# A change to a kernel

A Trainium2 kernel in raw Bass. Each change is traced through the code before it is run; then its result is given, and at the end why.

## The inputs

From the reference program:

~~~python
D_MODEL = 1024
BATCH = 1
SEQ = 512
DEPTH = 1
GRID_W = 64
CTX_LEN = 256
FNET_DIM = 512
FNET_GROUPS = 4
FNET_GROUP_DIM = FNET_DIM // FNET_GROUPS
HG_DIM = 512
HG_HEADS = 4
HG_HEAD_DIM = HG_DIM // HG_HEADS
HG_CHUNK = 16
D_FF = 2816
CONV_K = 3
N_MOD = 6
EPS = 1e-6
OFF_FNET = 0
OFF_Q = OFF_FNET + FNET_DIM
OFF_FF = OFF_Q + HG_DIM
OFF_FB = OFF_FF + HG_DIM
OFF_I = OFF_FB + HG_DIM
OFF_G = OFF_I + HG_DIM
OFF_GA = OFF_G + HG_DIM
OFF_GB = OFF_GA + D_MODEL
IN_DIM = OFF_GB + D_MODEL
DEPTH_2 = 2
N_MIXERS = 2
RET_HEADS = 4
RET_QK_DIM = D_MODEL // RET_HEADS
RET_V_DIM = 2 * D_MODEL // RET_HEADS
RET_CHUNK = 128
DECAY_EXP_FWD = 5.0
DECAY_EXP_BWD = 5.5
ROPE_BASE = 10000.0
CONV_WIDTH = 3
FFN_HIDDEN = -(-8 * D_MODEL // (3 * 256)) * 256
N_RET_LAYERS = (DEPTH_2 + N_MIXERS - 1) // N_MIXERS
N_CONV_LAYERS = DEPTH_2 // N_MIXERS
_drawn_inputs = setup_inputs
def setup_inputs(seed=0):
    out = dict(first_inputs(seed))
    for name, value in second_inputs(seed + 1).items():
        if name != "x":
            out[name + "_2"] = value
    return out
def setup_inputs(seed=0):
    import zlib
    import numpy as np
    out = dict(_drawn_inputs(seed))
    spreads = {}
    factors = {'ctx': 8.0,
     'c_ctx': 8.0,
     'hg_lb': 8.0,
     'hg_onorm_g': 4.394,
     'ffn_conv_b': 8.0,
     'norm_mix_2': 3.888,
     'norm_ffn_2': 6.544,
     'final_norm_2': 2.698}
    for name, (base, spread) in spreads.items():
        noise = np.random.default_rng([zlib.crc32(name.encode()), seed]).standard_normal(out[name].shape)
        drawn = base * np.exp(spread * noise) if base else spread * noise
        out[name] = jnp.asarray(drawn.astype(out[name].dtype))
    for name, factor in factors.items():
        out[name] = (out[name] * factor).astype(out[name].dtype)
    return out
~~~

## The kernel

This version passes the check below. Parts that the changes do not touch are left out, as marked.

~~~python
from contextlib import ExitStack
import numpy as np
import concourse.bass as bass
from concourse import mybir
F32 = mybir.dt.float32
F32R = mybir.dt.float32r
I32 = mybir.dt.int32
ALU = mybir.AluOpType
ACT = mybir.ActivationFunctionType
P = 128
D = 1024
KT = D // P
L, LC = 512, 256
LT, LCT = L // P, LC // P
GRID = 64
ROWS = L // GRID
FF = 2816
HT = FF // P
HEADS = 4
# ... lines 20 to 22 left out
BLK = KT * P
RING = 4
RAW = 2
AHEAD = RING - 1
# ... lines 27 to 32 left out
B_OUT = B_MERGE + 24
B_UP = B_OUT + 8
B_DOWN = B_UP + 2 * HT
B_RET = B_DOWN + HT
# ... lines 37 to 41 left out
B_SD1 = B_SW1 + 2 * HT
N_BLOCKS = B_SD1 + HT
COLS = {}
_at = 0
for _name, _n in [("c", 8), ("c_ctx", 8), ("norm1", 8), ("norm2", 8), ("final1", 8), ("lb0", 4),
                  ("lb1", 4), ("onorm", 4), ("conv", HT * 20), ("ada_b", 144), ("mix", 16),
                  ("ffn", 16), ("final2", 8), ("sconv", 24)]:
    COLS[_name] = _at
    _at += _n
N_COLS = _at
KEYS = LT + LCT
DEC_W = L + (LT - 1) * P
# ... lines 54 to 60 stand in the diff
    def plus(self, n):
        return Block(self.at + n, self.i, self.per)
    def count(self, n=0):
        return self.at + n if self.i is None else self.i * self.per + (self.at + n)
    def loads(self):
        first = 16 * (self.at // RAW + 1)
        return first if self.i is None else self.i * (16 * self.per // RAW) + first
def program(nc, wstream, ada_kn, ada_nk, x_in, ctx1_in, ctx2_in, cols_in, crow_in, ident_in, masks_in,
            dft1_in, dft2_in, rope_in, dec_in, out):
    with ExitStack() as ctx:
        def sem(name):
            return ctx.enter_context(nc.semaphore(name))
# ... lines 73 to 82 left out
        w_raw = [sb(f"w_raw{s}", [P, BLK]) for s in range(RAW)]
        w_hi = [sb(f"w_hi{s}", [P, BLK], F32R) for s in range(RING)]
        w_lo = [sb(f"w_lo{s}", [P, BLK], F32R) for s in range(RING)]
# ... lines 86 to 98 left out
        ones = sb("ones", [P, P])
# ... lines 100 to 117 left out
        std = sb("std", [P, L], F32, r_scr + 4 * KB)
# ... lines 119 to 121 left out
        for n, at in ((1, r_arena + 72 * KB), (2, r_hx + 16 * KB)):
# ... lines 123 to 166 left out
        sgate = [sb(f"sgate{s}", [P, L], F32, r_hc + (88 + 2 * s) * KB) for s in range(2)]
        hidden = [sb(f"hidden{s}", [P, L], F32, r_hc + (92 + 2 * s) * KB) for s in range(2)]
# ... lines 169 to 185 left out
        rsq = [sb(f"rsq{s}", [P, L], F32, r_scr + 2 * KB * s) for s in range(2)]
# ... lines 187 to 196 left out
        bank = [ctx.enter_context(nc.psum_tensor(f"bank{n}", [P, L], F32)) for n in range(8)]
        bx, by = bank[0:2], bank[2:4]
        bn = bank[5]
        bw = bank[6:8]
        rbanks = [by[0], by[1], bx[0], bx[1], bw[0], bw[1]]
        acc = [[bw[0], bank[4]], [bw[1], bn]]
        raw_ready = [sem(f"raw_ready{s}") for s in range(RAW)]
        hi_ready, lo_ready, block_done = sem("hi_ready"), sem("lo_ready"), sem("block_done")
        x_free, y_free = sem("x_free"), sem("y_free")
        ada_in = [sem(f"ada_in{s}") for s in range(2)]
        ada_done = sem("ada_done")
        ada_cols = sem("ada_cols")
        x_landed, ctx_landed = sem("x_landed"), sem("ctx_landed")
        cols_landed, crow_landed, ident_landed = sem("cols_landed"), sem("crow_landed"), sem("ident_landed")
        dft1_landed, dft2_landed, masks_landed = sem("dft1_landed"), sem("dft2_landed"), sem("masks_landed")
        ada0_in = [sem(f"ada0_in{k}") for k in range(KT)]
        consts, crow_silu, scol_ready = sem("consts"), sem("crow_silu"), sem("scol_ready")
        turned, ada0_mm, ada0_rows, ada0_turned, ada0_ready = (
            sem("turned"), sem("ada0_mm"), sem("ada0_rows"), sem("ada0_turned"), sem("ada0_ready"))
        mod_ready = sem("mod_ready")
        lb_ready = sem("lb_ready")
        f_ready, k_ready, v_ready = sem("f_ready"), sem("k_ready"), sem("v_ready")
        kc_level, kc_turned, kd_ready, s0_mm, s_ready = (
            sem("kc_level"), sem("kc_turned"), sem("kd_ready"), sem("s0_mm"), sem("s_ready"))
        gs_ready = sem("gs_ready")
        level_ready, level_mm, chunk_ready = sem("level_ready"), sem("level_mm"), sem("chunk_ready")
        k_gathered = sem("k_gathered")
        k_turned, kd_copied, upd_mm, upd_done = sem("k_turned"), sem("kd_copied"), sem("upd_mm"), sem("upd_done")
        o_mm, o_ready, osq_ready, osum_mm, ostd, orstd, on_ready, yb_f, yb_h, yb_l = (
            sem("o_mm"), sem("o_ready"), sem("osq_ready"), sem("osum_mm"), sem("ostd"), sem("orstd"),
            sem("on_ready"), sem("yb_f"), sem("yb_h"), sem("yb_l"))
        pq_mm, pq_ready, ya_mm, ya_f, ya_h, ya_l = (
            sem("pq_mm"), sem("pq_ready"), sem("ya_mm"), sem("ya_f"), sem("ya_h"), sem("ya_l"))
        m_f, m_h, m_l = sem("m_f"), sem("m_h"), sem("m_l")
        tap_done, silu_done, hid_f, hid_h = sem("tap_done"), sem("silu_done"), sem("hid_f"), sem("hid_h")
# ... lines 232 to 237 stand in the diff
        ro_mm, ro_done, rsum_mm, rstd_s, rstd_r = (
            sem("ro_mm"), sem("ro_done"), sem("rsum_mm"), sem("rstd_s"), sem("rstd_r"))
        ry_t, ry_f, ry_h, ry_l = sem("ry_t"), sem("ry_f"), sem("ry_h"), sem("ry_l")
        sw_h = [sem("sw_h0"), sem("sw_h1")]
        sw_l = [sem("sw_l0"), sem("sw_l1")]
        cpad_zero, cacc_step, cy_f, cy_h, cy_l = (
            sem("cpad_zero"), sem("cacc_step"), sem("cy_f"), sem("cy_h"), sem("cy_l"))
        turned_out, out_copied, out_stored = sem("turned_out"), sem("out_copied"), sem("out_stored")
        class Norm:
            def __init__(self, sems, scratch, n=0, split=0):
                (self.sq_ready, self.summed, self.mm, self.root, self.rec, self.scaled, self.hi, self.lo) = sems
                self.once, self.tiles, self.split_tiles, self.sums = n, KT * n, KT * split, (KT - 2) * n
                self.sq, self.std, self.rstd = scratch
        def norm_sems(name):
            return [sem(f"{name}_{n}") for n in ("sq", "summed", "mm", "root", "rec", "scaled", "hi", "lo")]
# ... lines 253 to 256 left out
        def split_hi(act, b):
            nb = b.plus(AHEAD)
            if nb.at >= N_BLOCKS:
                return
            act.wait_ge(raw_ready[nb.at % RAW], nb.loads())
            if nb.at >= RING:
                act.wait_ge(block_done, nb.count(1 - RING))
            nc.scalar.activation(w_hi[nb.at % RING][:], w_raw[nb.at % RAW][:], ACT.Copy).then_inc(hi_ready, 1)
        def split_lo(dve, b):
            nb = b.plus(AHEAD)
            if nb.at >= N_BLOCKS:
                return
            dve.wait_ge(hi_ready, nb.count(1))
            nc.vector.tensor_tensor(w_lo[nb.at % RING][:], w_raw[nb.at % RAW][:],
                                    w_hi[nb.at % RING][:].bitcast(F32), ALU.subtract).then_inc(lo_ready, 1)
        def ada_load(act, a, i=None, per=0):
# ... lines 273 to 275 left out
            src = ada_nk[a] if i is None else ada_nk[bass.ds(n, 1)].rearrange("o p n -> (o p) n")
            act.dma_start(ada_raw[a % 2][:], src).then_inc(ada_in[a % 2], 16)
        def ada_reduce(dve, a, row, i=None, per=0, row_c=None):
# ... lines 279 to 292 left out
            if i is None:
                dst, bcol = ada[:, a:a + 1], cols[:, bias:bias + 1]
            else:
                dst, bcol = ada[:, bass.ds(n, 1)], cols[:, bass.ds(n + (COLS["ada_b"] + 16), 1)]
# ... lines 297 to 311 left out
        def square(act, nm, j, src, n=L):
# ... lines 313 to 340 left out
        def norm_lo(dve, nm, src, n, gain, shift, dst_hi, dst_lo):
# ... lines 342 to 348 left out
            for j in range(KT):
                if j >= 2:
                    dve.wait_ge(nm.lo, nm.tiles + j - 1)
                nc.vector.scalar_tensor_tensor(out=tnorm[j % 2][:, :n], in0=src[:, j, :], scalar=gain(j),
                                               in1=nm.rstd[:, :n], op0=ALU.mult, op1=ALU.mult).then_inc(nm.scaled, 1)
# ... lines 354 to 357 left out
        def rms_dve(dve, nm, gain):
            norm_rec(dve, nm)
            dve.wait_ge(nm.rec, nm.once + 1)
            for j in range(KT):
                nc.vector.scalar_tensor_tensor(out=res[:, j, :], in0=res[:, j, :], scalar=gain(j), in1=rstd[:],
                                               op0=ALU.mult, op1=ALU.mult).then_inc(nm.lo, 1)
# ... lines 364 to 377 left out
        def decay_keys(k_of, t_in, l, t_out):
# ... lines 379 to 382 left out
            if t_out is not None:
                t = t_in.rearrange("p (b h) -> p b h", h=2)
                ins = nc.vector.tensor_tensor(t_out, t[:, :, 0], t[:, :, 1], ALU.mult)
            return ins
        def decay_queries(c, t_in, l):
            bwd, fwd = (hq[:, c, d].rearrange("p h n -> p (h n)") for d in range(2))
            nc.vector.tensor_tensor(halves(fwd, l, True), halves(fwd, l, True), half_decay(t_in, 1, l, False), ALU.mult)
            nc.vector.tensor_tensor(halves(bwd, l, False), halves(bwd, l, False), half_decay(t_in, 0, l, True), ALU.mult)
        S_ENTER_F = [s_init[:, 0]] + [hk[:, c, 0] for c in range(LT - 1)]
        S_ENTER_B = [hk[:, c + 1, 1] for c in range(LT - 1)] + [s_init[:, 1]]
        UPDATES = [(0, 0), (LT - 1, 1), (1, 0), (LT - 2, 1), (2, 0), (LT - 3, 1)]
        JX = {"turn": 0, "gates": 8, "q": 16, "merge": 28, "up": 44, "turn2": 88, "ret": 96, "sw0": 96 + 10 * HEADS}
        JX["cin"] = JX["sw0"] + HT
# ... lines 396 to 402 stand in the diff
        JY["sw1"] = JY["cout"] + 8
        JY["sd1"] = JY["sw1"] + HT
        JY["end"] = JY["sd1"] + 8
        def before(base_count, i, per):
            return base_count if i is None else i * per + base_count
        def per_head(i, m, n):
# ... lines 409 to 415 stand in the diff
            return bx[job % 2]
        def take_y(pe, job, i=None, per=0):
            if job >= 2:
                pe.wait_ge(y_free, before(job - 1, i, per))
            return by[job % 2]
        def down_jobs(first_block):
            for ct in range(KT):
                yield ct, [(Block(first_block + (ct * HT + k) // KT), (ct * HT + k) % KT, k) for k in range(HT)]
        block = ctx.enter_context(nc.Block())
        @block.sync
        def _(sp):
# ... lines 427 to 430 left out
            for k in range(KT):
                sp.dma_start(ada_w0[:, k, :], ada_kn[k]).then_inc(ada0_in[k], 16)
                if k == KT // 2:
                    for s in range(RAW):
                        sp.dma_start(w_raw[s][:], wstream[s]).then_inc(raw_ready[s], 16)
# ... lines 436 to 439 left out
            with sp.Fori(0, N_BLOCKS // RAW - 1) as i:
                for s in range(RAW):
                    n = i * RAW + (s + RAW)
                    sp.wait_ge(lo_ready, i * RAW + (s + 1))
# ... lines 444 to 457 left out
        def hidden_down_pe(pe, first_block, job0, hid_ready, ready0, beside):
            for ct, tiles in down_jobs(first_block):
                dst = take_y(pe, job0 + ct)
# ... lines 461 to 500 left out
        def square_pe(pe, first_block, jy, m_hi_, m_lo_, ready):
            for j in range(KT):
                b = Block(first_block + j)
                dst = take_y(pe, jy + j)
# ... lines 505 to 511 left out
        def values_pe(pe, b0, dsts, i=None, per=0):
# ... lines 513 to 528 left out
        def _(pe):
# ... lines 530 to 599 left out
            for c0 in (0, 2):
                for r in range(LEVELS + 1):
                    for c in (c0, c0 + 1):
# ... lines 603 to 605 left out
                        for h in range(HEADS):
                            dst = bw[c % 2][:, h * P:(h + 1) * P]
# ... lines 608 to 640 left out
            def o_pe(c):
                if c >= 2:
                    pe.wait_ge(osq_ready, c - 1)
                for h in range(HEADS):
                    dst = bw[c % 2][:, h * P:(h + 1) * P]
# ... lines 646 to 685 left out
            with pe.Fori(0, 2) as i:
                for u in range(4):
                    for kind in range(2):
                        b = Block(B_MERGE + 3 * u + kind, i, 12)
                        dst = take_x(pe, JX["merge"] + 2 * u + kind, i, 8)
                        pe.wait_ge(lo_ready, b.count(1))
# ... lines 692 to 696 left out
                    pe.wait_ge(lo_ready, b.count(1))
                    pe.wait_ge(ya_l, HEADS)
                    pe.wait_ge(yb_l, LT)
                    for br, (yh, yl) in enumerate(((ya_hi, ya_lo), (yb_hi, yb_lo))):
                        dst = take_y(pe, JY["merge"] + 2 * u + br, i, 8)
# ... lines 702 to 715 left out
            def context_pe(job):
                if job == 0:
                    pe.wait_ge(ctx2_landed, 16)
                if job < 4:
                    for j in (2 * job, 2 * job + 1):
                        dst = take_x(pe, JX["turn2"] + j)
                        for t in range(LCT):
                            ins = nc.tensor.transpose(dst[:, t * P:(t + 1) * P], ctx2_tok[:, t, j * P:(j + 1) * P], ident[:])
                        ins.then_inc(turned2, 1)
                if job == 5:
                    norm_pe(pe, nmc, LC, bank[4])
            hidden_down_pe(pe, B_DOWN, JY["down"], hid_l, 2, context_pe)
            norm_pe(pe, nf1, L, bn)
            norm_pe(pe, nmx, L, bn)
            def wo_pe(b0, jy, i, ready):
                for n in range(4):
# ... lines 732 to 738 stand in the diff
                            wh, wl = wtile(b, HEADS * u + k)
                            ins = three(dst[:], [(wh, wl, ry_hi[:, k, :], ry_lo[:, k, :])], k == 0, k == HEADS - 1)
                        ins.then_inc(wo_half if u == 0 else block_done, 1)
            def head_pe(i):
                b0, jx, jy, ob, oy = head_blocks(i)
                if i is None:
# ... lines 745 to 751 stand in the diff
                        ins = three(dst[:], [(wh, wl, hx_hi[:, k, :], hx_lo[:, k, :])], k == 0, k == KT - 1)
                    if n >= 2:
                        dc = take_x(pe, jx + n - 2, i, 10)
                        if i is None:
                            pe.wait_ge(nmc.lo, nmc.tiles + KT)
                        for k in range(KT):
                            wh, wl = wtile(b, k)
# ... lines 759 to 774 stand in the diff
                for n in range(4):
                    b = Block(b0 + ob + 8 + n, i, 16)
                    if n < 2:
                        pe.wait_ge(rv_l, per_head(i, KEYS, n + 3))
                    dst = take_x(pe, jx + 2 + n, i, 10)
                    pe.wait_ge(lo_ready, b.count(1))
                    for k in range(KT):
                        wh, wl = wtile(b, k)
                        ins = three(dst[:], [(wh, wl, hx_hi[:, k, :], hx_lo[:, k, :])], k == 0, k == KT - 1)
                    ins.then_inc(block_done, 1)
                pe.wait_ge(rv_l, per_head(i, KEYS, KEYS))
                for e in range(HEADS):
                    dst = take_x(pe, jx + 6 + e, i, 10)
                    for s in range(KEYS):
                        if e == 0:
                            pe.wait_ge(sc_l, per_head(i, KEYS, s + 1))
                        cut = slice(e * P, (e + 1) * P)
# ... lines 792 to 803 stand in the diff
            wo_pe(B_SW0 - 4, JY["sw0"] - 8, None, lambda k: HEADS * (HEADS - 1) + k)
            norm_pe(pe, nffn0, L, bn)
            swiglu_pe(pe, B_SW0, JX["sw0"], JY["sw0"], nffn0)
            hidden_down_pe(pe, B_SD0, JY["sd0"], sw_l[0], 0, none)
            norm_pe(pe, nmix1, L, bn)
            def cin_job(u, kind):
                return (Block(B_CIN + 3 * u + kind), take_x(pe, JX["cin"] + 2 * u + kind) if kind < 2 else
                        take_y(pe, JY["cin"] + u))
# ... lines 812 to 831 left out
        def swiglu_act(act, w, first_block, jx, jy, ada0_at):
            with act.Fori(0, HT // 2) as i:
                for u in range(2):
# ... lines 835 to 838 left out
                    act.wait_ge(block_done, b.count(1))
                    act.wait_ge(lo_ready, b.count(AHEAD - 1))
                    nc.scalar.activation(sw[u][:], bx[(jx + u) % 2][:], ACT.Silu).then_inc(x_free, 1)
# ... lines 842 to 844 left out
                    act.wait_ge(y_free, before(jy + u + 1, i, 2))
# ... lines 846 to 871 left out
        def _(act):
# ... lines 873 to 922 left out
            for t in range(LT + LCT):
                dst = v_x[:, t, :] if t < LT else v_c[:, t - LT, :]
# ... lines 925 to 981 left out
            for c in range(LT):
                for n in (2 * c, 2 * c + 1):
                    act.wait_ge(pq_mm, n + 1)
                    nc.scalar.activation(pq[:, n // 2, 2 * (n % 2):2 * (n % 2) + 2, :].rearrange("p g n -> p (g n)"),
                                         by[n % 2][:], ACT.Copy).then_inc(pq_ready, 1)
# ... lines 987 to 989 left out
                nc.scalar.activation(yb_hi[:, :, c * P:(c + 1) * P],
                                     yt[c % 2][:].rearrange("p (h n) -> p h n", h=HEADS), ACT.Copy).then_inc(yb_h, 1)
            for g in range(HEADS):
                act.wait_ge(ya_mm, g + 1)
                nc.scalar.activation(ya_hi[:, g, :], bw[g % 2][:], ACT.Copy).then_inc(ya_h, 1)
            act.wait_ge(yb_l, LT)
            act.wait_ge(ya_l, HEADS)
            with act.Fori(0, 2) as i:
                for u in range(4):
                    for kind in range(2):
# ... lines 1000 to 1002 left out
                        act.wait_ge(block_done, b.count(1))
                        nc.scalar.activation((gate_a if kind == 0 else gate_b)[u % 2][:], bx[kind][:], ACT.Sigmoid)\
                            .then_inc(x_free, 1)
# ... lines 1006 to 1009 left out
                    nc.scalar.activation(m_hi[:, bass.ds(i * 4 + u, 1), :].rearrange("p o n -> p (o n)"), mt[u % 2][:],
                                         ACT.Copy).then_inc(m_h, 1)
# ... lines 1012 to 1016 left out
            def conv_in(i, s, at):
                for k in range(2):
                    b = Block(B_UP + 2 * (at + s) + k, i, 4)
                    split_hi(act, b)
                    act.wait_ge(block_done, b.count(1))
                    act.wait_ge(hid_l, before(at + s + 1, i, 2))
                    cw = COLS["conv"] + 20 * (at + s) + 10 * k
                    centre, bias = ((cols[:, bass.ds(i * 40 + (cw + t), 1)] if i is not None else
                                     cols[:, cw + t:cw + t + 1]) for t in (4, 9))
                    src = bx[k][:].rearrange("p (r c) -> p r c", r=ROWS)
# ... lines 1027 to 1034 stand in the diff
                nc.scalar.activation(dst, hidden[s][:], ACT.Copy).then_inc(hid_h, 1)
            nc.scalar.activation(table_col[:], eps_col[:], ACT.Silu)
            conv_in(None, 0, 0)
            with act.Fori(0, HT // 2 - 1) as i:
                conv_in(i, 1, 0)
                conv_out(i, 0, 0)
                conv_in(i, 0, 2)
                conv_out(i, 1, 0)
            conv_in(None, 1, HT - 2)
            conv_out(None, 0, HT - 2)
            conv_out(None, 1, HT - 2)
            def context_act(job):
                if job < 4:
                    for j in (2 * job, 2 * job + 1):
                        act.wait_ge(turned2, j + 1)
                        nc.scalar.activation(ctx2_t[:, j, :], bx[j % 2][:, :LC], ACT.Copy).then_inc(x_free, 1)
                if job == 4:
                    for j in range(KT):
                        act.wait_ge(x_free, JX["turn2"] + j + 1)
# ... lines 1054 to 1059 left out
            act.wait_ge(block_done, B_RET)
            norm_root(act, nf1, L, bn)
# ... lines 1062 to 1065 left out
            norm_root(act, nmx, L, bn)
            norm_hi(act, nmx, L, lambda j: ada[:, 32 + j:33 + j], hx_hi)
            norm_hi(act, nmc, LC, lambda j: ada_c[:, j:j + 1], hc_hi)
            act.wait_ge(nmc.lo, nmc.tiles + KT)
            def head_act(i):
                b0, jx, jy, ob, oy = head_blocks(i)
                a0 = 48 if i is None else 56
# ... lines 1073 to 1079 stand in the diff
                    act.wait_ge(rot_f, per_head(i, 4, n + 1))
                    nc.scalar.activation((rq_hi if n < 2 else rk_hi)[:, n % 2, :L], rot[n % 2][:], ACT.Copy)\
                        .then_inc(rot_h, 1)
                for n in range(4):
                    b = Block(b0 + n, i, 16)
                    if n >= 1 or i is None:
# ... lines 1086 to 1089 left out
                    if n >= 2:
                        act.wait_ge(block_done, b.count(1))
                        nc.scalar.activation(rk_hi[:, n - 2, L:], bx[n % 2][:, :LC], ACT.Copy).then_inc(kc_h, 1)
                rotated_hi(3)
                if i is not None:
                    for n in range(4):
                        split_hi(act, Block(b0 + 4 + n, i, 16))
                for n in range(4):
                    split_hi(act, Block(b0 + ob + 4 + n, i, 16))
                    ada_load(act, a0 + n + 5, i, 8)
                act.wait_ge(block_done, Block(b0 + ob + 7, i, 16).count(1))
                for t in range(KEYS):
                    nc.scalar.activation(rv_hi[:, t, :], rbanks[t][:], ACT.Copy).then_inc(rv_h, 1)
                for n in range(4):
                    b = Block(b0 + ob + 8 + n, i, 16)
# ... lines 1105 to 1122 stand in the diff
                    nc.scalar.activation(ry_hi[:, e, :], rt[e % 2][:], ACT.Copy).then_inc(ry_h, 1)
            head_act(None)
            with act.Fori(0, HEADS - 1) as i:
                head_act(i)
            for n in range(4):
                if n >= 1:
                    split_hi(act, Block(B_SW0 - 4 + n))
                    for j in (2 * n - 2, 2 * n - 1):
                        act.wait_ge(y_free, JY["sw0"] - 8 + j + 1)
                        square(act, nffn0, j, res)
            for j in (KT - 2, KT - 1):
                act.wait_ge(y_free, JY["sw0"] - 8 + j + 1)
# ... lines 1135 to 1143 left out
            with act.Fori(0, 2) as i:
                for u in range(4):
                    for kind in range(2):
                        b = Block(B_CIN + 3 * u + kind, i, 12)
                        split_hi(act, b)
                        act.wait_ge(block_done, b.count(1))
                        nc.scalar.activation((cb if kind == 0 else cc)[u % 2][:], bx[kind][:], ACT.Copy)\
                            .then_inc(x_free, 1)
# ... lines 1152 to 1154 left out
                    nc.scalar.activation(cy_hi[:, bass.ds(i * 4 + u, 1), :].rearrange("p o n -> p (o n)"), cacc[u % 2][:],
                                         ACT.Copy).then_inc(cy_h, 1)
# ... lines 1157 to 1218 left out
        def _(dve):
# ... lines 1220 to 1279 left out
            for c0 in (0, 2):
# ... lines 1281 to 1283 left out
                for r in range(LEVELS + 1):
                    for c in (c0, c0 + 1):
# ... lines 1286 to 1289 left out
                        src = bw[c % 2][:].rearrange("p (h n) -> p h n", h=HEADS)
# ... lines 1291 to 1338 left out
            with dve.Fori(0, 2) as i:
                for u in range(4):
# ... lines 1341 to 1343 left out
                    dve.wait_ge(block_done, Block(B_MERGE + 3 * u + 2, i, 12).count(1))
                    dve.wait_ge(x_free, before(JX["merge"] + 2 * u + 2, i, 8))
                    nc.vector.tensor_tensor(gate_a[u % 2][:], gate_a[u % 2][:], by[0][:], ALU.mult).then_inc(y_free, 1)
                    nc.vector.tensor_tensor(gate_b[u % 2][:], gate_b[u % 2][:], by[1][:], ALU.mult).then_inc(y_free, 1)
                    dve.wait_ge(y_free, before(JY["merge"] + 2 * u + 2, i, 8))
                    nc.vector.tensor_tensor(mt[u % 2][:], gate_a[u % 2][:], gate_b[u % 2][:], ALU.add).then_inc(m_f, 1)
# ... lines 1350 to 1352 left out
                    nc.vector.tensor_tensor(m_lo[:, ms, :].rearrange("p o n -> p (o n)"), mt[u % 2][:],
                                            m_hi[:, ms, :].rearrange("p o n -> p (o n)").bitcast(F32),
                                            ALU.subtract).then_inc(m_l, 1)
            dve.wait_ge(ada_cols, 32)
            square_dve(dve, B_OUT, JY["out"], lambda j: ada[:, j:j + 1], n2)
            def modulation(at, gain_at, count, v=0, src=None):
                s = ada if src is None else src
                nc.vector.scalar_tensor_tensor(out=mod_a[:, v, :], in0=s[:, at:at + 8], scalar=1.0,
                                               in1=cols[:, gain_at:gain_at + 8], op0=ALU.add,
                                               op1=ALU.mult).then_inc(mod_ready, 1)
                dve.wait_ge(mod_ready, count)
            modulation(16, COLS["norm2"], 3)
            dve.wait_ge(y_free, JY["out"] + 8)
# ... lines 1366 to 1368 left out
            with dve.Fori(0, HT // 2) as i:
                for s in range(2):
                    dve.wait_ge(x_free, before(JX["up"] + 2 * s + 2, i, 4))
                    for n, (k, t) in enumerate(TAPS):
                        if n >= 2:
                            dve.wait_ge(tap_done, before(16 * s + n - 1, i, 32))
                        cw = i * 40 + (COLS["conv"] + 20 * s + 10 * k + t)
                        grid = acc[s][k][:].rearrange("p (r c) -> p r c", r=ROWS)
# ... lines 1377 to 1386 stand in the diff
                    for j in range(KT):
                        add_square(dve, nmc, j, LC)
                if job == 6:
                    norm_rec(dve, nmc, LC)
            down_dve(dve, B_DOWN, JY["down"], lambda j: ada[:, 24 + j:25 + j], nf1,
                     lambda n: ada_reduce(dve, 32 + n, ROW_C2, row_c=ROW_CTX2) if n < 16 else None, context_dve)
            dve.wait_ge(y_free, JY["down"] + 8)
# ... lines 1394 to 1405 left out
            def wo_dve(b0, jy, i, head0, split_from=0, nm=None):
                for n in range(4):
                    b = Block(b0 + n, i, 16)
                    if n >= split_from:
                        split_lo(dve, b)
                    for u in range(2):
                        j = 2 * n + u
                        if u == 0:
                            dve.wait_ge(wo_half, before(4 * head0 + n + 1, i, 4))
                        else:
                            dve.wait_ge(block_done, b.count(1))
                        nc.vector.scalar_tensor_tensor(out=res[:, j, :], in0=by[u][:], scalar=ada[:, 48 + j:49 + j],
                                                       in1=res[:, j, :], op0=ALU.mult, op1=ALU.add)\
                            .then_inc(y_free, 1)
# ... lines 1420 to 1426 stand in the diff
                b0, jx, jy, ob, oy = head_blocks(i)
                a0 = 48 if i is None else 56
                def rotated_lo(n):
                    dve.wait_ge(rot_h, per_head(i, 4, n + 1))
                    hi, lo = (t[:, n % 2, :L] for t in ((rq_hi, rq_lo) if n < 2 else (rk_hi, rk_lo)))
                    nc.vector.tensor_tensor(lo, rot[n % 2][:], hi.bitcast(F32), ALU.subtract).then_inc(rot_l, 1)
                for n in range(4):
                    b = Block(b0 + n, i, 16)
                    if n >= 1 or i is None:
# ... lines 1436 to 1442 stand in the diff
                                    for at in (0, ROWS))
                    else:
                        cos, sin = (rope[:, at:at + GRID].rearrange("p (o c) -> p o c", o=1).to_broadcast([P, ROWS, GRID])
                                    for at in (2 * ROWS, 2 * ROWS + GRID))
                    nc.vector.tensor_tensor(own, src, cos, ALU.mult)
# ... lines 1448 to 1460 stand in the diff
                        rotated_lo(n - 1)
# ... lines 1462 to 1468 stand in the diff
                for t in range(KEYS):
                    dve.wait_ge(rv_h, per_head(i, KEYS, t + 1))
                    nc.vector.tensor_tensor(rv_lo[:, t, :], rbanks[t][:], rv_hi[:, t, :].bitcast(F32), ALU.subtract)\
                        .then_inc(rv_l, 1)
                dve.wait_ge(dec_landed, per_head(i, 16, 16))
                def scores_lo(s):
                    dve.wait_ge(sc_h, per_head(i, KEYS, s + 1))
                    nc.vector.tensor_tensor(rsc_lo[:, s, :], rt[s % 2][:], rsc_hi[:, s, :].bitcast(F32), ALU.subtract)\
                        .then_inc(sc_l, 1)
                for s in range(KEYS):
                    dve.wait_ge(sc_mm, per_head(i, KEYS, s + 1))
                    if s == 2:
                        split_lo(dve, Block(b0 + ob + 8, i, 16))
                    if s >= 2:
                        dve.wait_ge(sc_l, per_head(i, KEYS, s - 1))
# ... lines 1484 to 1495 stand in the diff
                nc.vector.reciprocal(rstd[:], std[:]).then_inc(rstd_r, 1)
                dve.wait_ge(rstd_r, per_head(i, 1, 1))
                dve.wait_ge(ro_done, per_head(i, HEADS, HEADS))
                dve.wait_ge(x_free, before(jx + 6, i, 10))
                def gated_lo(e):
                    dve.wait_ge(ry_f, per_head(i, HEADS, e + 1))
                    dve.wait_ge(ry_h, per_head(i, HEADS, e + 1))
                    nc.vector.tensor_tensor(ry_lo[:, e, :], rt[e % 2][:], ry_hi[:, e, :].bitcast(F32), ALU.subtract)\
                        .then_inc(ry_l, 1)
                for e in range(HEADS):
                    if e >= 2:
                        dve.wait_ge(ry_l, per_head(i, HEADS, e - 1))
                    nc.vector.tensor_tensor(rt[e % 2][:], ro[:, e, :], rstd[:], ALU.mult).then_inc(ry_t, 1)
                    dve.wait_ge(ry_t, per_head(i, HEADS, e + 1))
                    nc.vector.tensor_tensor(rt[e % 2][:], rt[e % 2][:], rg[:, e, :], ALU.mult).then_inc(ry_f, 1)
# ... lines 1511 to 1513 left out
                dve.wait_ge(ry_l, per_head(i, HEADS, HEADS))
# ... lines 1515 to 1527 left out
            dve.wait_ge(y_free, JY["sd0"] + 8)
# ... lines 1529 to 1534 left out
            with dve.Fori(0, 2) as i:
                for u in range(4):
# ... lines 1537 to 1539 left out
                    dve.wait_ge(block_done, Block(B_CIN + 3 * u + 2, i, 12).count(1))
                    dve.wait_ge(x_free, before(JX["cin"] + 2 * u + 2, i, 8))
                    nc.vector.tensor_tensor(cpad[s][:, 1:L + 1], cc[s][:], by[u % 2][:], ALU.mult).then_inc(y_free, 1)
                    dve.wait_ge(y_free, before(JY["cin"] + u + 1, i, 4))
# ... lines 1544 to 1554 left out
                    nc.vector.tensor_tensor(cacc[s][:], cacc[s][:], cb[s][:], ALU.mult).then_inc(cy_f, 1)
# ... lines 1556 to 1558 left out
                    nc.vector.tensor_tensor(cy_lo[:, ms, :].rearrange("p o n -> p (o n)"), cacc[s][:],
                                            cy_hi[:, ms, :].rearrange("p o n -> p (o n)").bitcast(F32),
                                            ALU.subtract).then_inc(cy_l, 1)
            square_dve(dve, B_COUT, JY["cout"], lambda j: ada[:, 96 + j:97 + j], nffn1)
            modulation(112, COLS["ffn"] + 8, 8)
            dve.wait_ge(y_free, JY["cout"] + 8)
# ... lines 1565 to 1569 left out
            dve.wait_ge(y_free, JY["sd1"] + 8)
            rms_dve(dve, nf2, lambda j: col("final2", j))
        @block.gpsimd
        def _(pool):
            pool.wait_ge(n2.lo, n2.tiles + KT)
            for s in range(2):
# ... lines 1576 to 1602 stand in the diff
        return w.reshape(r // P, P, n // cols, cols).transpose(2, 1, 0, 3)
    def tall(w):
        r, n = w.shape
        t = w.reshape(r // P, P, n // P, P).transpose(2, 0, 1, 3).reshape(-1, KT, P, P)
        return t.transpose(0, 2, 1, 3)
    def rows(w):
# ... lines 1609 to 1619 left out
    ret, w_o = inputs["ret_w_qkvg_2"][0], inputs["ret_w_o_2"][0]
# ... lines 1621 to 1700 left out
~~~

## The check

Each version is built for the chip and then run in the instruction-level simulator with its race detector on. The run must end, and the outputs must be finite and agree with the reference within bounds. A version can fail by a data race, a semaphore race, a deadlock, NaN or inf, wrong values, a read of memory that it has not written, or a refusal by the build. The simulator fills memory that was never written with NaN and refuses most reads of bytes that still belong to an earlier tile.

## Change 1, to the kernel above

~~~diff
--- before.py
+++ after.py
@@ -54,7 +54,6 @@
 DEC_N = DEC_W + LCT * L
 ROW_C2, ROW_C, ROW_CTX2 = range(3)
 TAPS = [(k, t) for t in range(9) if t != 4 for k in range(2)]
-GATE_TAPS = len(TAPS) - 1
 class Block:
     def __init__(self, at, i=None, per=0):
         self.at, self.i, self.per = at, i, per
@@ -232,6 +231,7 @@
         hid_l = sem("hid_l")
         ctx2_landed, turned2, rope_landed, dec_landed = (
             sem("ctx2_landed"), sem("turned2"), sem("rope_landed"), sem("dec_landed"))
+        rot_p, ro_sum = sem("rot_p"), sem("ro_sum")
         rot_f, rot_h, rot_l, kc_h = sem("rot_f"), sem("rot_h"), sem("rot_l"), sem("kc_h")
         rv_h, rv_l, sc_mm, sc_h, sc_l = sem("rv_h"), sem("rv_l"), sem("sc_mm"), sem("sc_h"), sem("sc_l")
         wo_half = sem("wo_half")
@@ -396,7 +396,7 @@
         JX["sw1"] = JX["cin"] + 16
         JX["end"] = JX["sw1"] + HT
         JY = {"turn": 0, "gates": 8, "merge": 16, "out": 32, "down": 40, "ret": 48,
-              "sw0": 48 + 18 * HEADS}
+              "sw0": 48 + 16 * HEADS}
         JY["sd0"] = JY["sw0"] + HT
         JY["cin"] = JY["sd0"] + 8
         JY["cout"] = JY["cin"] + 8
@@ -409,7 +409,7 @@
             return n if i is None else i * m + (m + n)
         def head_blocks(i):
             return ((B_RET, JX["ret"], JY["ret"], 0, 0) if i is None else
-                    (B_RET + 12, JX["ret"] + 10, JY["ret"] + 10, 4, 8))
+                    (B_RET + 12, JX["ret"] + 10, JY["ret"] + 8, 4, 8))
         def take_x(pe, job, i=None, per=0):
             if job >= 2:
                 pe.wait_ge(x_free, before(job - 1, i, per))
@@ -732,7 +732,7 @@
                     b = Block(b0 + n, i, 16)
                     pe.wait_ge(lo_ready, b.count(1))
                     for u in range(2):
-                        dst = take_y(pe, jy + 2 * n + u, i, 18)
+                        dst = take_y(pe, jy + 2 * n + u, i, 16)
                         for k in range(HEADS):
                             if n == 0 and u == 0:
                                 pe.wait_ge(ry_l, ready(k + 1))
@@ -745,7 +745,7 @@
                     pair_pe(pe, nmx, [(Block(b0 + n), take_y(pe, jy + n)) for n in range(2)])
                 for n in range(2 if i is None else 0, 4):
                     b = Block(b0 + n, i, 16)
-                    dst = take_y(pe, jy + n, i, 18)
+                    dst = take_y(pe, jy + n, i, 16) if n < 2 else bw[n - 2]
                     pe.wait_ge(lo_ready, b.count(1))
                     for k in range(KT):
                         wh, wl = wtile(b, k)
@@ -759,16 +759,17 @@
                             ins = three(dc[:, :LC], [(wh, wl, hc_hi[:, k, :], hc_lo[:, k, :])], k == 0, k == KT - 1)
                     ins.then_inc(block_done, 1)
                 if i is not None:
-                    wo_pe(b0 + 4, jy + 4, i, lambda k: before(k, i, HEADS))
+                    wo_pe(b0 + 4, jy + 2, i, lambda k: before(k, i, HEADS))
                 pe.wait_ge(x_free, before(jx + 2, i, 10))
-                pe.wait_ge(y_free, before(jy + oy + 4, i, 18))
+                pe.wait_ge(y_free, before(jy + oy + 2, i, 16))
+                pe.wait_ge(rot_p, per_head(i, 2, 2))
                 values_pe(pe, b0 + ob + 4, rbanks, i, 16)
                 pe.wait_ge(rot_l, per_head(i, 4, 4))
                 pe.wait_ge(x_free, before(jx + 2, i, 10))
                 for s in range(KEYS):
                     if s < 2:
                         pe.wait_ge(rv_l, per_head(i, KEYS, s + 1))
-                    dst = take_y(pe, jy + oy + 4 + s, i, 18)
+                    dst = take_y(pe, jy + oy + 2 + s, i, 16)
                     ins = three(dst[:], [(rk_hi[:, dt, s * P:(s + 1) * P], rk_lo[:, dt, s * P:(s + 1) * P],
                                           rq_hi[:, dt, :], rq_lo[:, dt, :]) for dt in range(2)], True, True)
                     ins.then_inc(sc_mm, 1)
@@ -792,12 +793,10 @@
                         ins = three(dst[:], [(rv_hi[:, s, cut], rv_lo[:, s, cut], rsc_hi[:, s, :], rsc_lo[:, s, :])],
                                     s == 0, s == KEYS - 1)
                     ins.then_inc(ro_mm, 1)
-                    if e >= 1:
-                        pe.wait_ge(x_free, before(jx + 6 + e, i, 10))
-                        nc.tensor.matmul(bn[:], ones[:], rsq[(e - 1) % 2][:], start=(e == 1), stop=False)\
-                            .then_inc(rsum_mm, 1)
+                pe.wait_ge(ro_sum, per_head(i, 2, 2))
+                nc.tensor.matmul(bn[:], ones[:], std[:], start=True, stop=False)
                 pe.wait_ge(x_free, before(jx + 10, i, 10))
-                nc.tensor.matmul(bn[:], ones[:], rsq[(HEADS - 1) % 2][:], start=False, stop=True).then_inc(rsum_mm, 1)
+                nc.tensor.matmul(bn[:], ones[:], rsq[1][:], start=False, stop=True).then_inc(rsum_mm, 1)
             head_pe(None)
             with pe.Fori(0, HEADS - 1) as i:
                 head_pe(i)
@@ -1027,8 +1026,10 @@
                     nc.scalar.activation(zpad[s][k][:, 1:ROWS + 1, 1:GRID + 1], src, ACT.Copy)
                     nc.scalar.activation(acc[s][k][:], bx[k][:], ACT.Identity, scale=centre, bias=bias).then_inc(x_free, 1)
             def conv_out(i, s, at):
-                act.wait_ge(tap_done, before(16 * (at + s) + GATE_TAPS, i, 32))
-                nc.scalar.activation(sgate[s][:], acc[s][0][:], ACT.Silu).then_inc(silu_done, 1)
+                act.wait_ge(tap_done, before(16 * (at + s) + 15, i, 32))
+                nc.scalar.activation(sgate[s][:], acc[s][0][:], ACT.Silu)
+                act.wait_ge(tap_done, before(16 * (at + s) + 16, i, 32))
+                nc.scalar.activation(hidden[s][:], acc[s][1][:], ACT.Copy).then_inc(silu_done, 1)
                 act.wait_ge(hid_f, before(at + s + 1, i, 2))
                 dst = hid_hi[:, at + s, :] if i is None else \
                     hid_hi[:, bass.ds(i * 2 + (at + s), 1), :].rearrange("p o n -> p (o n)")
@@ -1073,7 +1074,7 @@
                 if i is None:
                     act.wait_ge(ada_done, 48)
                 else:
-                    act.wait_ge(y_free, before(jy, i, 18))
+                    act.wait_ge(y_free, before(jy, i, 16))
                 src = dec_in[0] if i is None else dec_in[bass.ds(i + 1, 1)].rearrange("o p n -> (o p) n")
                 act.dma_start(dec[:], src).then_inc(dec_landed, 16)
                 def rotated_hi(n):
@@ -1105,18 +1106,18 @@
                     split_hi(act, b)
                     if n == 0:
                         for s in range(KEYS):
-                            act.wait_ge(y_free, before(jy + oy + 5 + s, i, 18))
+                            act.wait_ge(y_free, before(jy + oy + 3 + s, i, 16))
                             nc.scalar.activation(rsc_hi[:, s, :], rt[s % 2][:], ACT.Copy).then_inc(sc_h, 1)
                     act.wait_ge(block_done, b.count(1))
                     nc.scalar.activation(rg[:, n, :], bx[n % 2][:], ACT.Silu).then_inc(x_free, 1)
                 for e in range(HEADS):
                     act.wait_ge(ro_mm, per_head(i, HEADS, e + 1))
                     nc.scalar.activation(ro[:, e, :], bx[e % 2][:], ACT.Copy).then_inc(ro_done, 1)
-                    if e >= 2:
-                        act.wait_ge(rsum_mm, per_head(i, HEADS, e - 1))
-                    nc.scalar.activation(rsq[e % 2][:], bx[e % 2][:], ACT.Square).then_inc(x_free, 1)
+                    if e == 3:
+                        act.wait_ge(ro_sum, per_head(i, 2, 1))
+                    nc.scalar.activation((std if e == 0 else rsq[e % 2])[:], bx[e % 2][:], ACT.Square).then_inc(x_free, 1)
                 split_hi(act, Block(b0 + ob + 12, i, 16))
-                act.wait_ge(rsum_mm, per_head(i, HEADS, HEADS))
+                act.wait_ge(rsum_mm, per_head(i, 1, 1))
                 nc.scalar.activation(std[:], bn[:], ACT.Sqrt, scale=1.0 / L, bias=eps_col[:]).then_inc(rstd_s, 1)
                 for e in range(HEADS):
                     act.wait_ge(ry_f, per_head(i, HEADS, e + 1))
@@ -1377,10 +1378,6 @@
                         nc.vector.scalar_tensor_tensor(
                             out=grid, in0=zpad[s][k][:, t // 3:t // 3 + ROWS, t % 3:t % 3 + GRID],
                             scalar=cols[:, bass.ds(cw, 1)], in1=grid, op0=ALU.mult, op1=ALU.add).then_inc(tap_done, 1)
-                    dve.wait_ge(tap_done, before(16 * s + 16, i, 32))
-                    dve.wait_ge(silu_done, before(s + 1, i, 2))
-                    dve.wait_ge(hid_l, before(s + 1, i, 2))
-                    nc.vector.tensor_tensor(hidden[s][:], sgate[s][:], acc[s][1][:], ALU.mult).then_inc(hid_f, 1)
             dve.wait_ge(lo_ready, B_DOWN + AHEAD)
             def context_dve(job):
                 if job == 4:
@@ -1420,7 +1417,7 @@
                         if nm is not None and u == 1:
                             add_square(dve, nm, j - 3)
                             add_square(dve, nm, j - 2)
-                dve.wait_ge(y_free, before(jy + 8, i, 18))
+                dve.wait_ge(y_free, before(jy + 8, i, 16))
                 if nm is not None:
                     add_square(dve, nm, KT - 2)
             def head_dve(i):
@@ -1436,7 +1433,7 @@
                         split_lo(dve, b)
                     ada_reduce(dve, a0 + n, ROW_C2, i, 8)
                     dve.wait_ge(block_done, b.count(1))
-                    src, ht = by[n % 2][:].rearrange("p (r c) -> p r c", r=ROWS), n % 2
+                    src, ht = (by if n < 2 else bw)[n % 2][:].rearrange("p (r c) -> p r c", r=ROWS), n % 2
                     own, other = (t[:].rearrange("p (r c) -> p r c", r=ROWS) for t in rt)
                     if ht == 0:
                         cos, sin = (rope[:, at:at + ROWS].rearrange("p (r o) -> p r o", o=1).to_broadcast([P, ROWS, GRID])
@@ -1448,13 +1445,16 @@
                     for h0, h1 in ((0, 64), (64, 128)):
                         to = 64 - h0
                         ins = nc.vector.tensor_tensor(other[to:to + 64], src[h0:h1], sin[h0:h1], ALU.mult)
-                    ins.then_inc(y_free, 1)
+                    ins.then_inc(y_free if n < 2 else rot_p, 1)
                     if n >= 2:
                         dve.wait_ge(kc_h, per_head(i, 2, n - 1))
                         nc.vector.tensor_tensor(rk_lo[:, n - 2, L:], bx[n % 2][:, :LC],
                                                 rk_hi[:, n - 2, L:].bitcast(F32), ALU.subtract).then_inc(x_free, 1)
                         dve.wait_ge(rot_l, per_head(i, 4, n - 1))
-                    dve.wait_ge(y_free, before(jy + n + 1, i, 18))
+                    if n < 2:
+                        dve.wait_ge(y_free, before(jy + n + 1, i, 16))
+                    else:
+                        dve.wait_ge(rot_p, per_head(i, 2, n - 1))
                     nc.vector.tensor_tensor(rot[n % 2][:], rt[0][:], rt[1][:], ALU.add).then_inc(rot_f, 1)
                     dve.wait_ge(rot_f, per_head(i, 4, n + 1))
                     if n >= 1:
@@ -1462,7 +1462,7 @@
                 rotated_lo(3)
                 if i is not None:
                     dve.wait_ge(ada_cols, 56)
-                    wo_dve(b0 + 4, jy + 4, i, 0)
+                    wo_dve(b0 + 4, jy + 2, i, 0)
                 for n in range(4):
                     split_lo(dve, Block(b0 + ob + 4 + n, i, 16))
                     ada_reduce(dve, a0 + 4 + n, ROW_C2, i, 8)
@@ -1484,12 +1484,17 @@
                     w = (LT - 1 - s) * P if s < LT else DEC_W + (s - LT) * L
                     nc.vector.tensor_tensor(rt[s % 2][:], by[s % 2][:], dec[:, w:w + L], ALU.mult).then_inc(y_free, 1)
                     if s >= 1:
-                        dve.wait_ge(y_free, before(jy + oy + 4 + s, i, 18))
+                        dve.wait_ge(y_free, before(jy + oy + 2 + s, i, 16))
                         scores_lo(s - 1)
-                dve.wait_ge(y_free, before(jy + oy + 4 + KEYS, i, 18))
+                dve.wait_ge(y_free, before(jy + oy + 2 + KEYS, i, 16))
                 scores_lo(KEYS - 1)
                 for n in range(1, 4):
                     split_lo(dve, Block(b0 + ob + 8 + n, i, 16))
+                for e in (1, 2):
+                    dve.wait_ge(x_free, before(jx + 7 + e, i, 10))
+                    if e == 2:
+                        dve.wait_ge(ro_sum, per_head(i, 2, 1))
+                    nc.vector.tensor_tensor(std[:], std[:], rsq[e % 2][:], ALU.add).then_inc(ro_sum, 1)
                 split_lo(dve, Block(b0 + ob + 12, i, 16))
                 dve.wait_ge(sc_l, per_head(i, KEYS, KEYS))
                 dve.wait_ge(rstd_s, per_head(i, 1, 1))
@@ -1576,27 +1581,34 @@
                 nc.gpsimd.memset(zpad[s][0][:], 0.0)
                 nc.gpsimd.memset(zpad[s][1][:], 0.0).then_inc(hid_l, 1)
             pool.wait_ge(lo_ready, B_UP + AHEAD)
-            def split_pair(i, at):
-                for k in range(2):
-                    nb = Block(B_UP + 2 * at + k + AHEAD, i, 4)
-                    pool.wait_ge(hi_ready, nb.count(1))
-                    nc.gpsimd.tensor_tensor(w_lo[nb.at % RING][:], w_raw[nb.at % RAW][:],
-                                            w_hi[nb.at % RING][:].bitcast(F32), ALU.subtract).then_inc(lo_ready, 1)
+            def split(i, u):
+                nb = Block(B_UP + u + AHEAD, i, 4)
+                pool.wait_ge(hi_ready, nb.count(1))
+                nc.gpsimd.tensor_tensor(w_lo[nb.at % RING][:], w_raw[nb.at % RAW][:],
+                                        w_hi[nb.at % RING][:].bitcast(F32), ALU.subtract).then_inc(lo_ready, 1)
+            def gated(i, s, at):
+                pool.wait_ge(silu_done, before(at + s + 1, i, 2))
+                nc.gpsimd.tensor_tensor(hidden[s][:], sgate[s][:], hidden[s][:], ALU.mult).then_inc(hid_f, 1)
             def hidden_lo(i, s, at):
+                pool.wait_ge(hid_f, before(at + s + 1, i, 2))
                 pool.wait_ge(hid_h, before(at + s + 1, i, 2))
                 hi, lo = (h[:, at + s, :] if i is None else
                           h[:, bass.ds(i * 2 + (at + s), 1), :].rearrange("p o n -> p (o n)")
                           for h in (hid_hi, hid_lo))
                 nc.gpsimd.tensor_tensor(lo, hidden[s][:], hi.bitcast(F32), ALU.subtract).then_inc(hid_l, 1)
-            split_pair(None, 0)
+            split(None, 0)
+            split(None, 1)
             with pool.Fori(0, HT // 2 - 1) as i:
-                split_pair(i, 1)
-                hidden_lo(i, 0, 0)
-                split_pair(i, 2)
-                hidden_lo(i, 1, 0)
-            split_pair(None, HT - 1)
-            hidden_lo(None, 0, HT - 2)
-            hidden_lo(None, 1, HT - 2)
+                for s in range(2):
+                    split(i, 2 + 2 * s)
+                    gated(i, s, 0)
+                    split(i, 3 + 2 * s)
+                    hidden_lo(i, s, 0)
+            split(None, 2 * HT - 2)
+            split(None, 2 * HT - 1)
+            for s in range(2):
+                gated(None, s, HT - 2)
+                hidden_lo(None, s, HT - 2)
 def stream_blocks(inputs):
     def tiles(w, cols=P):
         r, n = w.shape
~~~

### Trace

1. The hunks in order:
 - `GATE_TAPS` goes; it was 15.
 - Semaphores `rot_p` and `ro_sum` are added.
 - `JY["sw0"]` becomes 48+16*HEADS = 112. `head_blocks` steps jy by 8 after the first head.
 - `wo_pe`, the q/k jobs, scores and y_free waits use period 16. q/k n = 2, 3 go to `bw[n - 2]`.
 - PE waits for `rot_p` before `values_pe`, and the scores move to jy+oy+2.
 - The four `rsum` matmuls become two, over `std` and `rsq[1]`.
 - `conv_out` (ACT) copies acc[s][1] into `hidden[s]`.
 - ACT period edits: e = 0 squares go to `std`, there is a ro_sum wait at e = 3, and rsum_mm counts 1 per head.
 - DVE loses the gating multiply.
 - DVE rotary reads bw for n >= 2 and increments rot_p. DVE adds squares into `std`.
 - Pool takes the gating multiply and splits blocks one at a time.

2. Does y-job numbering close? Head None uses jy+0, 1 for q and jy+2..7 for six scores, so 8 jobs, 48..55. A loop head has jy = 56: q 56, 57; wo jy+2..9 = 58..65; scores jy+oy+2+s with oy = 8 = 66..71. That is 16 jobs. Three trips end at 104, and the last wo starts at `JY["sw0"] - 8` = 104. All bases are even, so `by[job%2]` agrees with `by[u]`, `by[n % 2]` and `by[s % 2]`. y_free increments are 2 from rotary (`y_free if n < 2 else rot_p`), 8 from wo and 6 from scores: 16. The numbering agrees.

3. Do the shifted waits name the right counts?
 - Before values, `before(jy + oy + 2, i, 16)` is 50 in head None (q freed) and 66 in trip 0 (q and wo freed).
 - ACT waits `jy + oy + 3 + s`: for s = 0 in trip 0 that is 67, the first score multiply.
 - DVE's s = 1 wait is 67, so score 0 is finished before `scores_lo(0)`. The end wait, jy+oy+2+6, is 72.
 - `wo_dve(b0 + 4, jy + 2, ...)` ends on jy+10 = 66.
 - The dec reload waits y_free jy = 56 in trip 0 and 72 in trip 1, when every score that read the old `dec` is done.

 All match.

4. bw for q/k: who last touched those banks? Within a head, `rbanks` puts values 4 and 5 in bw[0], bw[1]. They are read by ACT (rv_h), then DVE (rv_l). PE passes `pe.wait_ge(rv_l, per_head(i, KEYS, KEYS))` before the output products, so the next head's q/k writes to bw follow those reads. In head None the earlier tenant is acc[0][0] and acc[1][0]. ACT's Silu of those precedes hid_f, hid_h and hid_l of that tile. The down product is handed hid_l with base 2 and consumes every hidden tile, so PE is past them.

 In the other direction, does `values_pe` overwrite bw[0] while DVE reads q/k n = 2? PE waits `rot_p, per_head(i, 2, 2)`: 2 in head None, then 4, 6, 8. rot_p is attached to the last sine product, which follows the cosine product reading the same bank on DVE's strict FIFO. While PE fills bw[1], DVE reads bw[0], a different bank. The wo jobs use by meanwhile. This closes.

5. Rotary sum: `rot_p, per_head(i, 2, n - 1)` is 1 for n = 2 and 2 for n = 3 in head None. Each wait comes after that n's own increment on the same engine, so it cannot hang, and the fresh rt values are covered. `src` takes `bw[n % 2]`: n = 2 gives bw[0], matching PE's bw[n-2]. DVE reads only after block_done of that block. Closed.

6. Are the sums of squares right? ACT: e=0 → std, e=1 → rsq[1], e=2 → rsq[0], e=3 → rsq[1]. x_free before squares is jx+6 (2 context, 4 gates), so the squares give jx+7..jx+10. DVE e=1 waits jx+8, so std and rsq[1] are written; it adds and sets ro_sum 1. ACT e=3 waits ro_sum 1 before overwriting rsq[1]. DVE e=2 waits jx+9 and ro_sum 1, adds rsq[0], and sets ro_sum 2. PE waits ro_sum 2, multiplies `std`, then waits jx+10 and adds rsq[1]. The total is sq0+sq1+sq2+sq3, and one rsum_mm per head matches `per_head(i, 1, 1)`.

7. Does `std` get written too early? `r_scr + 4 * KB` lies past rsq[0..1] (0 to 4 KB), so these do not overlap. ACT's e=0 Square follows the previous head's reciprocal through rstd_r and ry_f. ACT's Sqrt into std waits for rsum_mm on the second matmul; the Trainium skill's PSUM page says matmuls start and complete in program order, so the first one's read of std is over. rsq[1] at next head's e=1 follows rsum_mm; rsq[0] at next e=2 follows ro_sum 2 through PE and rsum_mm. bn is rewritten after that head's ro_sum 2, which needs squares ACT issues after the earlier Sqrt. If another left-out tenant shared these bytes with rt, scores_lo has finished by then, because ro_mm needs all sc_l.

8. Can the two DVE adds hang? They follow split_lo for ob+9..ob+11 and precede split_lo(ob+12). They need squares 0..2, which need ro_mm 1..3, which need sc_l (finished) and the gate jobs. The gate jobs need blocks ob+8..ob+11, whose lows come from split_lo(ob+5..ob+8), all earlier. ACT's split_hi(ob+11) needs a raw load released by the low of ob+12, which is split_lo(ob+9), also earlier. ACT's e=3 wait needs only the first add. PE's wait for ro_sum sits after all four output groups, whose take_x needs only squares 0 and 1. There is no cycle.

9. Conv gating: which tap counts? TAPS alternates k, so tap 15 (index 14) is the last gate tap and tap 16 the last of k = 1. `conv_out` waits 15, reads acc[s][0], waits 16, reads acc[s][1]. While Silu reads bw[s], DVE's tap 16 is in bank4 or bn, a different bank. DVE may proceed to the other s, whose banks are separate. It returns to this s only after x_free from ACT's conv_in, issued on ACT after these reads. Copy carries silu_done; Silu precedes it on ACT, which the skill calls strict FIFO.

10. hidden and sgate reuse: hid_l starts at 2 from the memsets, and conv_in for tile n waits n+1, meaning tile n-2's hidden_lo is done. ACT rewrites hidden[s], sgate[s] only after that. Pool's gated waits silu_done n+1, multiplies in place and sets hid_f; ACT's hi copy waits hid_f; hidden_lo waits hid_f and hid_h. Both operands are SBUF fp32, so GpSimd touches no PSUM. hid_f now has a single incrementer, Pool.

11. Is the new Pool order live? Prologue: split 0, 1. Trip i = 0: split(2) needs the hi from conv_in tile 1, k=0. For that, PE's block 2 was already lowered before the prologue, and the raw load of block 5 needs the low of block 3 (split 0). conv_in k=1 loads block 6 after the low of block 4 (split 1), and PE's block 3 is lowered by split(0). Then ACT enters conv_out tile 0; Pool gated(0) answers; ACT copies hi; Pool does split(3) and hidden_lo(0).
 conv_in tile 2 needs the lows of blocks 5 and 6 (split 2, 3) and hid_l 3: present. conv_out tile 1 meets split(4), gated(1), split(5), hidden_lo(1).
 A middle trip, i = 5, is the same with blocks +20. The last trip, i = 9, reaches split 41; the tail does 42, 43, then tiles 20, 21, matching ACT's conv_in(21), conv_out(20), conv_out(21). The lo_ready total is unchanged.

12. Removed DVE waits on hid_l and silu_done: what else leaned on them? DVE's taps touch only zpad and acc, guarded by x_free, and their weights in cols, guarded by cols_landed. After the loop it still waits lo_ready B_DOWN+AHEAD before splitting, so Pool's and DVE's increments stay ordered. PE's later writes of bank4 and bn follow hid_l. The left-out ctx2 load cannot be checked.

13. Weighing: no fault stands. The riskiest new access is PE writing value tiles into bw over q/k halves still being rotated, closed by `pe.wait_ge(rot_p, per_head(i, 2, 2))`. Next is the reuse of rsq[1], closed by the ro_sum wait at e = 3. The forecast is a pass, with left-out buffer overlaps as the remaining doubt.

Verdict before the run: it passes the check (chance of passing: 88 in 100).

### Result

The version passed the check.

## Why change 1 passed

A near version deadlocked:

~~~text
DeadlockException: Deadlock detected!
simulate(): machine quiescent with 16 timeline(s) still parked — deadlock:
  Core 0: ACT waits for DVE, DVE waits for ACT.
  The program has branches, so an instruction said to be still to come may never run.
  Core 0: ACT is stuck at I-8457 (Activation, kernel.py:1118): ro_sum (Sem183) is 0 and must be >= 1. DVE I-11254 (TensorTensor, kernel.py:1498) would add 1, but comes 1 instruction after I-11252, where DVE is stuck; 3 more instructions would add to it.
[cut]
~~~

From that version to this one:

~~~diff
--- before.py
+++ after.py
@@ -1491,5 +1491,4 @@
                 for n in range(1, 4):
                     split_lo(dve, Block(b0 + ob + 8 + n, i, 16))
-                split_lo(dve, Block(b0 + ob + 12, i, 16))
                 for e in (1, 2):
                     dve.wait_ge(x_free, before(jx + 7 + e, i, 10))
@@ -1497,4 +1496,5 @@
                         dve.wait_ge(ro_sum, per_head(i, 2, 1))
                     nc.vector.tensor_tensor(std[:], std[:], rsq[e % 2][:], ALU.add).then_inc(ro_sum, 1)
+                split_lo(dve, Block(b0 + ob + 12, i, 16))
                 dve.wait_ge(sc_l, per_head(i, KEYS, KEYS))
                 dve.wait_ge(rstd_s, per_head(i, 1, 1))
~~~

The riskiest place is the new loop between ACT and DVE over the squares. ACT's fourth square overwrites `rsq[1]`, so it waits `ro_sum` for DVE's first add. Only after that loop does ACT issue `split_hi(act, Block(b0 + ob + 12, i, 16))`. DVE's `split_lo` of the same block waits `hi_ready`, which that call increments.

Here DVE issues both adds before that `split_lo`. The first add needs `x_free` jx+8 and the second jx+9, that is squares 0 to 2. None of these squares waits for `ro_sum`. The fourth square then goes, then `split_hi`, then `split_lo`.

The near version had `split_lo` of ob+12 above the adds. Its message shows ACT at `ro_sum` 0, needing 1, and DVE stuck at I-11252, ahead of the add I-11254. The target of 1 is that of `head_act(None)`. The part of the message printed here does not show what I-11252 waits for; by the code it is `hi_ready`, the only wait in `split_lo`, since the first add's own `x_free` jx+8 is already met by squares 0 and 1. Moving that one line below the adds is the whole difference.

The rule comes from the code and the message: each engine takes its instructions in order, so a wait must not stand ahead of the increment on which its own producer depends. The simulator's pass settles nothing about a chip; that is not run.

The trace in hindsight. The forecast was right. Step 8 decided it: the adds "precede split_lo(ob+12)" and "ACT's e=3 wait needs only the first add". It did not spell out that ACT's `split_hi` of ob+12 stands after the squares, which is why that order matters. Checked against the code, y jobs 48, 56 and 104 with 16 per trip, `x_free` jx+8 and jx+9, tap counts 15 and 16, and Pool splits 38 to 41 in the last trip all recount. Steps 7 and 12 left unseen buffer overlaps and the left-out ctx2 load open; the pass settles those for the simulator only.

To carry over. When a reduction moves to another engine and its producer must wait for it before reusing a scratch buffer, check that no wait ahead of the reduction on the consuming engine needs something the producer issues after that reuse, such as the next weight split.
